# A change to a kernel

A Trainium2 kernel in raw Bass. Each change is traced through the code before it is run; then its result is given, and at the end why.

## The inputs

From the reference program:

~~~python
D_MODEL = 1024
BATCH = 1
SEQ = 1024
DEPTH = 1
DEC_BATCH = 1
DEC_SEQ = 256
PAST_LEN = 128
D_MIX = D_MODEL
HEAD_DIM = 64
D_ATTN = D_MIX // 2
N_HEADS = D_ATTN // HEAD_DIM
N_KV_HEADS = 2
Q_PER_KV = N_HEADS // N_KV_HEADS
D_KV = N_KV_HEADS * HEAD_DIM
D_CONV = D_MIX - D_ATTN
CONV_WIDTH = 31
CONV_PAD = CONV_WIDTH // 2
D_IN = D_ATTN + 2 * D_KV + 2 * D_CONV
N_EXPERTS = 16
CAPACITY_FACTOR = 2
D_EXPERT = D_MODEL
GRID_W = 64
ROPE_THETA = 10000.0
ROPE_AXIS_DIM = HEAD_DIM // 2
Q_BLOCK = 128
EPS = 1e-6
kernel_name = "hybrid_conformer_axialgqa_ec_moe_encoder"
_drawn_inputs = setup_inputs
def setup_inputs(seed: int = 0) -> dict:
    key = jax.random.key(seed)
    ks = jax.random.split(key, 24)
    f32 = jnp.float32
    nrm = lambda k, shape, sc: jax.random.normal(k, shape, f32) * sc
    D = D_MODEL
    return {
        "x_prompt": nrm(ks[0], (BATCH, SEQ, D), 1.0),
        "x_sample": nrm(ks[1], (DEC_BATCH, DEC_SEQ, D), 1.0),
        "c_prompt": nrm(ks[2], (BATCH, D), 1.0),
        "c_sample": nrm(ks[3], (DEC_BATCH, D), 1.0),
        "ada_w": nrm(ks[4], (DEPTH, D, 6 * D), 0.5 * D ** -0.5),
        "ada_b": nrm(ks[5], (DEPTH, 6 * D), 0.02),
        "norm_mix": 1.0 + nrm(ks[6], (DEPTH, D), 0.05),
        "w_in": nrm(ks[7], (DEPTH, D, D_IN), D ** -0.5),
        "q_norm": 1.0 + nrm(ks[8], (DEPTH, HEAD_DIM), 0.05),
        "k_norm": 1.0 + nrm(ks[9], (DEPTH, HEAD_DIM), 0.05),
        "conv_w": nrm(ks[10], (DEPTH, CONV_WIDTH, 1, D_CONV), CONV_WIDTH ** -0.5),
        "conv_b": nrm(ks[11], (DEPTH, D_CONV), 0.02),
        "conv_ln_g": 1.0 + nrm(ks[12], (DEPTH, D_CONV), 0.05),
        "conv_ln_b": nrm(ks[13], (DEPTH, D_CONV), 0.02),
        "w_out": nrm(ks[14], (DEPTH, D_MIX, D), D_MIX ** -0.5),
        "norm_ffn": 1.0 + nrm(ks[15], (DEPTH, D), 0.05),
        "w_router": nrm(ks[16], (DEPTH, D, N_EXPERTS), D ** -0.5),
        "w_gate": nrm(ks[17], (DEPTH, N_EXPERTS, D, D_EXPERT), D ** -0.5),
        "w_up": nrm(ks[18], (DEPTH, N_EXPERTS, D, D_EXPERT), D ** -0.5),
        "w_down": nrm(ks[19], (DEPTH, N_EXPERTS, D_EXPERT, D), D_EXPERT ** -0.5),
    }
def setup_inputs(seed=0):
    import zlib
    import numpy as np
    out = dict(_drawn_inputs(seed))
    spreads = {}
    factors = {'ada_b': 3.94,
     'norm_mix': 6.786,
     'q_norm': 8.0,
     'k_norm': 8.0,
     'conv_b': 8.0,
     'conv_ln_g': 7.046,
     'conv_ln_b': 8.0,
     'norm_ffn': 5.212}
    for name, (base, spread) in spreads.items():
        noise = np.random.default_rng([zlib.crc32(name.encode()), seed]).standard_normal(out[name].shape)
        drawn = base * np.exp(spread * noise) if base else spread * noise
        out[name] = __import__('jax').numpy.asarray(drawn.astype(out[name].dtype))
    for name, factor in factors.items():
        out[name] = (out[name] * factor).astype(out[name].dtype)
    return out
~~~

## The kernel

This version passes the check below. Parts that the changes do not touch are left out, as marked.

~~~python
from contextlib import ExitStack
import numpy as np
import concourse.bass as bass
from concourse import mybir
F32 = mybir.dt.float32
F32R = mybir.dt.float32r
U32 = mybir.dt.uint32
ACT = mybir.ActivationFunctionType
ALU = mybir.AluOpType
AX = mybir.AxisListType
P = 128
D = 1024
KC = D // P
SP_TOK, SS_TOK = 1024, 256
TOK = SP_TOK + SS_TOK
NT = TOK // P
NPAIR = NT // 2
HD = 64
NH = 8
NKV = 2
QPK = NH // NKV
DA = NH * HD
DKV = NKV * HD
DC = D - DA
CC = DC // P
TAPS = 31
# ... lines 27 to 30 left out
CAP_P = 2 * SP_TOK // NE
CAP_S = 2 * SS_TOK // NE
CAP = CAP_P + CAP_S
EPS = 1e-6
LOWEST = -1.0
A_PROMPT = PAD
A_SAMPLE = PAD + SP_TOK + 2 * PAD
# ... lines 38 to 46 stand in the diff
ADA_BLOCKS = 6 * D // ADA_BLOCK
ROW_C, ROW_NMIX, ROW_NFFN, ROW_CB, ROW_LG, ROW_LB, ROW_AB = 0, 16, 24, 32, 36, 40, 44
ROWS = ROW_AB + 48
def encoder_layer(nc, x_p, x_s, c_p, c_s, ada_w, ada_b, norm_mix, w_in, q_norm, k_norm, conv_w, conv_b,
                  ln_g, ln_b, w_out, norm_ffn, w_router, w_gate, w_up, w_down, rope_cos, rope_sin,
                  y_p, y_s):
    xn_p = nc.dram_tensor("xn_prompt", (SP_TOK, D), F32).ap()
# ... lines 54 to 56 left out
    Z1 = small + 16384
    Z2 = Z1 + 81920
    Z3 = Z2 + 93184
    at = {"small": small}
    def put(name, shape, dt, offset):
        return nc.alloc_sbuf_tensor_at(name, shape, dt, offset=offset)
# ... lines 63 to 69 left out
    ones = keep("ones", [P, P])
    cols = keep("cols", [P, ROWS])
    taps = keep("taps", [P, CC, TAPS])
# ... lines 73 to 84 left out
    eps_col = keep("eps_col", [P, 1])
# ... lines 86 to 109 left out
    v_one = put("v_one", [P, NT, NKV, HD + 1], F32, Z2 + 61440)
    a_t = put("a_t", [P, CC, A_ROW], F32, Z2 + 71680)
    junk = put("junk", [P, D], F32, Z3 + 4096)
    qk = [put(f"qk{i}", [P, 10, HD], F32, Z3 + 8192 + 2560 * i) for i in range(2)]
    sq = put("sq", [P, 10, HD], F32, Z3 + 13312)
    rot1 = sq
    rot2 = put("rot2", [P, 10, HD], F32, Z3 + 15872)
# ... lines 117 to 123 stand in the diff
    mix_t = put("mix_t", [P, CC, TOK], F32, Z1 + 57344)
# ... lines 125 to 133 stand in the diff
    h2_t = put("h2_t", [P, KC, 2 * P], F32, Z2 + 65536)
    w_hi = put("w_hi", [P, KC, D], F32R, Z2)
# ... lines 136 to 142 stand in the diff
    aff_s = put("aff_s", [NE, SS_TOK], F32, Z2 + 88064)
    top_p = put("top_p", [NE, 2, CAP_P], F32, Z2 + 89088)
    top_s = put("top_s", [NE, 2, CAP_S], F32, Z2 + 90112)
    idx_p = put("idx_p", [NE, CAP_P], U32, Z2 + 90624)
    idx_s = put("idx_s", [NE, CAP_S], U32, Z2 + 91136)
# ... lines 148 to 160 left out
    with ExitStack() as ctx:
        two = [ctx.enter_context(nc.psum_tensor(f"banks{2 * i}", [P, 2, 512], F32)) for i in range(4)]
        def bank(k):
            return two[k // 2][:, k % 2, :]
        def sem(name):
            return ctx.enter_context(nc.semaphore(name))
# ... lines 167 to 175 left out
        fills_made = sem("fills_made")
# ... lines 177 to 187 left out
        x_squared = sem("x_squared")
# ... lines 189 to 192 left out
        t_free = [sem(f"t_free{i}") for i in range(2)]
# ... lines 194 to 203 left out
        rot1_ready = sem("rot1_ready")
        rot2_ready = sem("rot2_ready")
        rotated = sem("rotated")
        high_ready = sem("high_ready")
# ... lines 208 to 214 stand in the diff
        probs_ready = sem("probs_ready")
        turned = sem("turned")
        turn_bank_free = sem("turn_bank_free")
# ... lines 218 to 222 left out
        mean_ready = sem("mean_ready")
        centred = sem("centred")
        squared = sem("squared")
        var_ready = sem("var_ready")
        root_ready = sem("root_ready")
        inv_ready = sem("inv_ready")
        scaled = sem("scaled")
        conv_out = sem("conv_out")
# ... lines 231 to 282 left out
        n_turns = [0]
# ... lines 284 to 295 left out
        def group(p):
            return 1 if p == NPAIR - 1 else 0
# ... lines 298 to 309 left out
        STEPS = sum(ph[2] for ph in phases)
# ... lines 311 to 317 left out
        def last_tile(i, l, first):
            j, t0, _, s0 = phases[i]
            if first:
# ... lines 321 to 334 stand in the diff
            for r, src, n in ((ROW_C, c_p[0], KC), (ROW_C + KC, c_s[0], KC), (ROW_NMIX, norm_mix[0], KC),
                              (ROW_NFFN, norm_ffn[0], KC), (ROW_CB, conv_b[0], CC), (ROW_LG, ln_g[0], CC),
                              (ROW_LB, ln_b[0], CC), (ROW_AB, ada_b[0], 6 * KC)):
# ... lines 338 to 360 left out
            sp.wait_ge(qkv_ready, 2 * NT - 4)
            for b in range(ADA_FIRST, ADA_BLOCKS):
                i = b - ADA_FIRST
                if i == 1:
                    sp.wait_ge(qkv_ready, 2 * NT)
                if i >= 4:
# ... lines 367 to 372 stand in the diff
            down_view = w_down[0].rearrange("e (k q) (s n) -> e s q k n", q=P, n=MC)
            for p in range(NPAIR):
                if p == 0:
                    sp.wait_ge(conv_out, 3 * CC)
                    sp.wait_ge(out_copied, STEPS + 1)
# ... lines 378 to 391 left out
            sp.wait_ge(mix_ready, NT)
# ... lines 393 to 408 left out
        def _(pool):
            pool.memset(ident[:, :], 0.0).then_inc(ident_made, 1)
            pool.memset(ones[:, :], 1.0).then_inc(fills_made, 1)
            pool.memset(eps_col[:, :], EPS).then_inc(fills_made, 1)
# ... lines 413 to 415 left out
            pool.memset(a_t[:, :, 0:A_PROMPT], 0.0).then_inc(fills_made, 1)
            pool.memset(a_t[:, :, A_PROMPT + SP_TOK:A_SAMPLE], 0.0).then_inc(fills_made, 1)
            pool.memset(a_t[:, :, A_SAMPLE + SS_TOK:A_ROW], 0.0).then_inc(fills_made, 1)
            pool.memset(v_one[:, :, :, HD:HD + 1], 1.0).then_inc(fills_made, 1)
            for q in range(NT):
# ... lines 421 to 424 left out
                pool.tensor_tensor(sq[:, :, :], qk[a][:, :, :], qk[a][:, :, :], ALU.mult).then_inc(sq_ready, 1)
# ... lines 426 to 434 left out
            for n in (n_turns[0] - 2, n_turns[0] - 1):
                pool.wait_ge(t_free[n % 2], n // 2 + 1)
# ... lines 437 to 444 left out
            j0, t0, _, _ = phases[0]
# ... lines 446 to 484 left out
            def expert(e, more):
# ... lines 486 to 495 left out
                pool.indirect_dma_start(y_s[0], bass.IndirectOffsetOnAxis(i_now[0:CAP_S, 3:4], axis=0), ye_s[:, :], None,
                                        compute_op=ALU.add).then_inc(scattered, 16)
# ... lines 498 to 503 left out
        def _(act):
            act.wait_ge(cols_ready, 1)
            act.activation(silu_c[:, :], cols[:, ROW_C:ROW_C + 2 * KC], ACT.Silu).then_inc(silu_ready, 1)
# ... lines 507 to 513 left out
            def square_x(p):
# ... lines 515 to 517 left out
                for a in range(2):
                    if p or a:
                        act.wait_ge(x_squared, 2 * p + a)
                    act.activation(junk[:, :], x_in[:, a, :], ACT.Square, accum_out=ss_x[:, a:a + 1]).then_inc(x_squared, 1)
                act.wait_ge(x_squared, 2 * p + 2)
                act.activation(rt_x[:, :], ss_x[:, :], ACT.Sqrt, scale=1.0 / D, bias=eps_col[:, :]).then_inc(x_root, 1)
            def x_out(p, i):
                n = turn_at["x", p] + i
                act.wait_ge(t_ready[n % 2], n // 2 + 1)
                for c in range(2):
                    k = 2 * i + c
                    last = act.activation(h_t[:, (p + 1) % 2, k, :], bank(n % 2)[:, 256 * c:256 * (c + 1)], ACT.Identity,
                                          scale=a1[:, k, group(p):group(p) + 1],
                                          bias=mod[:, SHIFT1 + k, group(p):group(p) + 1])
                last.then_inc(t_free[n % 2], 1)
# ... lines 533 to 544 left out
            def copies(p, a):
# ... lines 546 to 556 left out
                act.activation(rt_q[:, a, :], ss_q[:, a, :], ACT.Sqrt, scale=1.0 / HD, bias=eps_col[:, :]).then_inc(q_root, 1)
# ... lines 558 to 563 left out
            act.wait_ge(fills_made, 6)
# ... lines 565 to 587 left out
                copies(p, 0)
                copies(p, 1)
            copy_rows(ADA_FIRST)
# ... lines 591 to 598 stand in the diff
            act.sem_inc(turn_bank_free, 2)
            def exponent(n, h, nk):
                act.wait_ge(max_ready, n + 1)
                act.activation(probs[:, h % 2, 0:P * nk], two[h % 2][:, :, :].rearrange("p b n -> p (b n)")[:, 0:P * nk], ACT.Exp,
                               bias=negmax[:, h:h + 1]).then_inc(probs_ready, 1)
            def probs_out(n, h, nk):
                act.wait_ge(weighed, n + 1)
                for half in range(2):
                    act.wait_ge(turned, 2 * n + half + 1)
                    kk = nk // 2
                    act.activation(probs_t[:, kk * half:kk * half + kk, h, :],
                                   bank(4 + half)[:, 0:kk * P].rearrange("p (k q) -> p k q", k=kk), ACT.Copy).then_inc(turn_bank_free, 1)
            def mix_out(step, t, j):
                act.wait_ge(out_turned, step + 1)
# ... lines 613 to 631 stand in the diff
                act.activation(w_hi[:, k, :], w_out_sb[:, k, :], ACT.Copy).then_inc(w_hi_ready, 1)
            exponent(0, 0, phases[0][2])
            for i, (j, t0, nt, s0) in enumerate(phases):
                def soft(l, first, last):
                    n = (l + s0) * QPK
                    nxt_nk = nt if not last else phases[i + 1][2] if i + 1 < len(phases) else None
                    for h in range(QPK):
# ... lines 639 to 645 left out
                if t0 == 0:
                    steps_of(act, nt, soft)
                else:
                    soft(0, True, False)
                    high_weights(4 * j)
                    high_weights(4 * j + 1)
                    soft(1, False, True)
# ... lines 653 to 680 stand in the diff
                if q >= 2:
                    act.wait_ge(xn_stored[a], 16 * (q // 2))
                    act.wait_ge(t2_ready[1], 2 * ((q - 2) // 2) + 2)
                if q:
                    act.wait_ge(x1_recip, q)
                act.activation(xn2[:, a, :], x1[:, a, :], ACT.Square, accum_out=ss_x[:, 0:1]).then_inc(x1_squared, 1)
                act.wait_ge(x1_squared, q + 1)
                act.activation(rt_x[:, 0:1], ss_x[:, 0:1], ACT.Sqrt, scale=1.0 / D, bias=eps_col[:, :]).then_inc(x1_root, 1)
            def h2_out(p):
                if p:
                    act.wait_ge(logits_ready, p)
                for i in range(0, 4, 2):
                    n = 4 * p + i
                    act.wait_ge(t2_ready[n % 2], n // 2 + 1)
                    for c in range(2):
                        k = 2 * i + c
                        last = act.activation(h2_t[:, k, :], bank(4 + n % 2)[:, 256 * c:256 * (c + 1)], ACT.Identity,
                                              scale=a2[:, k, group(p):group(p) + 1],
                                              bias=mod[:, SHIFT2 + k, group(p):group(p) + 1])
# ... lines 700 to 712 left out
            def exp_logits(g, t0, t1):
                act.wait_ge(router_shifted, g + 1)
                act.activation(aff[:, t0:t1, :], aff[:, t0:t1, :], ACT.Exp).then_inc(router_exp, 1)
# ... lines 716 to 721 left out
            def y_out(e, half):
                act.wait_ge(y_turned, 2 * e + half + 1)
                act.sem_inc(act_steps, 1)
                act.activation(ye_p[:, 512 * half:512 * half + 512], bank(6), ACT.Copy,
                               scale=g_top_p[:, bass.ds(e, 1)]).then_inc(ye_ready, 1)
                act.activation(ye_s[:, 512 * half:512 * half + 512], bank(7)[0:CAP_S, :], ACT.Copy,
                               scale=g_top_s[0:CAP_S, bass.ds(e, 1)]).then_inc(ye_ready, 1)
            act.wait_ge(top_ready, 4)
            act.sem_inc(ye_ready, 1)
            with act.Fori(0, NE) as e:
                for m in range(KC):
                    act.wait_ge(gate_ready, e * KC + m + 1)
                    act.activation(sil[:, m % 2, :], bank(m % 2)[:, 0:CAP], ACT.Silu).then_inc(silu_done, 1)
# ... lines 735 to 738 left out
        def _(pe):
# ... lines 740 to 767 left out
            def turn_x(p, i):
                n = turn_at["x", p] + i
                pe.wait_ge(x_normed, 2 * p + 2)
                if n >= 2:
                    pe.wait_ge(t_free[n % 2], n // 2)
# ... lines 773 to 777 left out
            def turn_q(p, a, i):
                n = turn_at["q", p, a] + i
                pe.wait_ge(rotated, 2 * p + a + 1)
                pe.wait_ge(t_free[n % 2], n // 2)
# ... lines 782 to 784 left out
            def project_u(p, i, part):
                if i == 0 and part == 0:
                    for b in range(2):
                        n = turn_at["x", p] + 2 + b
                        pe.wait_ge(t_free[n % 2], n // 2 + 1)
# ... lines 790 to 810 left out
            pe.wait_ge(rows_copied, ADA_FIRST)
# ... lines 812 to 841 left out
            def mod_block2(b):
                i = b - ADA_FIRST
                prior = 1 + (ADA_FIRST - 1 - i % 4) // 3 if i % 4 < 3 else 0
                mod_block(b, ada2[i % 4], (i % 4, prior + i // 4 + 1))
            pe.wait_ge(u_gated, CC * NPAIR)
            mod_block2(ADA_FIRST)
            for a in range(2):
# ... lines 849 to 857 stand in the diff
                pe.wait_ge(diag_ready, 4 * n + 4)
                if n >= 2:
                    pe.wait_ge(gate_rows_copied, n - 1)
                for i in range(4):
# ... lines 862 to 870 stand in the diff
                    pe.wait_ge(probs_ready, n - 1)
                k0 = P * t0
                for c in range(0, P * nk, 512):
                    w = min(512, P * nk - c)
                    for part, ks in enumerate((k_hi, k_lo)):
# ... lines 876 to 878 left out
            def turn_probs(n, h, nk):
                pe.wait_ge(probs_ready, n + 1)
                kk = nk // 2
                for half in range(2):
                    pe.wait_ge(turn_bank_free, 2 * n + half + 1)
# ... lines 884 to 887 left out
            def weigh(n, step, h, j, t0, nk):
# ... lines 889 to 891 left out
                for k in range(nk):
                    last = pe.matmul(bank(6)[:, (HD + 1) * h:(HD + 1) * (h + 1)], probs_t[:, k, h, :], v_one[:, t0 + k, j, :],
                                     start=(k == 0), stop=(k == nk - 1))
                last.then_inc(weighed, 1)
            def turn_out(step):
                pe.wait_ge(out_divided, step + 2)
                pe.wait_ge(out_copied, step + 1)
                for c in range(2):
# ... lines 900 to 919 stand in the diff
            j0, t00, nt0, _ = phases[0]
            scores(0, 0, j0, t00, nt0, first=True)
            scores(1, 1, j0, t00, nt0, first=True)
            for i, (j, t0, nt, s0) in enumerate(phases):
                def attend(l, first, last):
                    step = l + s0
# ... lines 926 to 928 left out
                    for h in range(QPK):
# ... lines 930 to 934 left out
                        if h:
                            weigh(n + h - 1, step, h - 1, j, t0, nt)
                        elif behind is not None:
                            weigh(n - 1, step, QPK - 1, *behind)
                        if h == 2 and behind is not None:
                            turn_out(l + (s0 - 1))
                if t0 == 0:
# ... lines 942 to 960 stand in the diff
                attn, conv = tile_parts(mix_lo, c_lo, q)
                pe.wait_ge(s_lo_ready, q + 1)
                for k in range(KC):
                    high = s_hi[:, q % 2, k, :]
                    low = attn[:, k, :] if k < CC else conv[:, k - CC, :]
                    for i, (s, w) in enumerate(((high, w_hi), (high, w_lo), (low, w_hi))):
# ... lines 967 to 990 left out
            pe.wait_ge(root_ready, 3)
            pe.wait_ge(out_copied, STEPS + 1)
# ... lines 993 to 1027 left out
            pe.wait_ge(mix_gated, NT)
# ... lines 1029 to 1087 left out
        def _(dve):
            dve.wait_ge(cols_turned, 1)
            dve.tensor_copy(cols[:, :], bank(0)[:, 0:ROWS]).then_inc(cols_ready, 1)
            dve.tensor_copy(taps[:, :, :], bank(0)[:, 128:128 + CC * TAPS].rearrange("p (c t) -> p c t", c=CC)).then_inc(cols_ready, 1)
            dve.wait_ge(gains_loaded, 64)
            dve.tensor_scalar(gains[:, 0, :], gains[:, 0, :], HD ** -0.5, None, ALU.mult).then_inc(gains_scaled, 1)
            dve.wait_ge(gains_scaled, 1)
            dve.tensor_scalar(ngains[:, :, :], gains[:, :, :], -1.0, None, ALU.mult).then_inc(gains_scaled, 1)
            dve.wait_ge(gains_scaled, 2)
            for g in range(2):
# ... lines 1098 to 1103 left out
                for b in range(2):
                    dve.tensor_tensor(out_c[:, :, :, b], cos_sb[:, :, :], over_tiles(gain[:, :, b]), ALU.mult).then_inc(tables_ready, 1)
                dve.tensor_tensor(out_s[:, :, :, 0], sin_sb[:, :, :], over_tiles(ngain[:, :, 1]), ALU.mult).then_inc(tables_ready, 1)
                dve.tensor_tensor(out_s[:, :, :, 1], sin_sb[:, :, :], over_tiles(gain[:, :, 0]), ALU.mult).then_inc(tables_ready, 1)
            def norm_x(p):
                dve.wait_ge(x_root, p + 1)
                dve.reciprocal(rs_x[:, :], rt_x[:, :]).then_inc(x_recip, 1)
                dve.wait_ge(x_recip, p + 1)
                for a in range(2):
                    dve.tensor_scalar(x_in[:, a, :], x_in[:, a, :], rs_x[:, a:a + 1], None, ALU.mult).then_inc(x_normed, 1)
            norm_x(0)
            dve.wait_ge(rows_turned, ADA_FIRST)
            dve.wait_ge(cols_ready, 2)
            def mod_cols(c0, c1):
                bias = cols[:, ROW_AB + c0:ROW_AB + c1].unsqueeze(2).to_broadcast([P, c1 - c0, 2])
                dve.tensor_tensor(mod[:, c0:c1, :], bank(7)[:, 2 * c0:2 * c1].rearrange("p (c g) -> p c g", g=2), bias,
                                  ALU.add).then_inc(mod_ready, 1)
            mod_cols(0, GATE1)
            dve.wait_ge(mod_ready, 1)
            def scale_of(out, norm_row, scale_col):
                gain = cols[:, norm_row:norm_row + KC].unsqueeze(2).to_broadcast([P, KC, 2])
                dve.scalar_tensor_tensor(out=out[:, :, :], in0=mod[:, scale_col:scale_col + KC, :], scalar=1.0, in1=gain,
                                         op0=ALU.add, op1=ALU.mult).then_inc(scale_ready, 1)
            scale_of(a1, ROW_NMIX, SCALE1)
            dve.wait_ge(scale_ready, 1)
            def x_out(p, i):
# ... lines 1130 to 1136 left out
                last.then_inc(t_free[n % 2], 1)
            def low_out(p, a, i):
# ... lines 1139 to 1150 left out
                last.then_inc(t_free[n % 2], 1)
            def qk_norm(q):
                a = q % 2
                dve.wait_ge(sq_ready, q + 1)
                dve.tensor_reduce(ss_q[:, a, :], sq[:, :, :], AX.X, ALU.add).then_inc(sq_summed, 1)
                dve.wait_ge(q_root, q + 1)
                dve.reciprocal(rs_q[:, a, :], rt_q[:, a, :]).then_inc(q_recip, 1)
                dve.wait_ge(q_recip, q + 1)
                dve.tensor_tensor(qk[a][:, :, :], qk[a][:, :, :], rs_q[:, a, :].unsqueeze(2).to_broadcast([P, 10, HD]),
                                  ALU.mult).then_inc(q_normed, 1)
                dve.wait_ge(q_normed, q + 1)
                for g, h0, nh in ((0, 0, NH), (1, NH, NKV)):
                    tab = rope_c[:, q % 8, g:g + 1, :].to_broadcast([P, nh, HD])
                    dve.tensor_tensor(rot1[:, h0:h0 + nh, :], qk[a][:, h0:h0 + nh, :], tab, ALU.mult).then_inc(rot1_ready, 1)
                dve.wait_ge(rot1_ready, 2 * q + 2)
                dve.wait_ge(rot2_ready, q + 1)
                dve.tensor_tensor(qk[a][:, :, :], rot1[:, :, :], rot2[:, :, :], ALU.add).then_inc(rotated, 1)
            def gate_u(p, i):
                n = CC * p + i
# ... lines 1170 to 1216 stand in the diff
            scale_of(a2, ROW_NFFN, SCALE2)
            for n in range(4):
                if n >= 2:
                    dve.wait_ge(gate_rows_ready, n - 1)
                for i in range(4):
                    k = GATE1 + 4 * (n % 2) + i
                    dve.tensor_scalar(diag[:, n % 2, i, :], ident[:, :], mod[:, k, n // 2:n // 2 + 1], None, ALU.mult).then_inc(diag_ready, 1)
# ... lines 1224 to 1226 left out
                                  ALU.max, negate=True).then_inc(max_ready, 1)
            def divide(step):
                dve.wait_ge(weighed, step * QPK + 2 * QPK)
                o = bank(6)[:, 0:QPK * (HD + 1)].rearrange("q (h d) -> q h d", h=QPK)
# ... lines 1231 to 1288 stand in the diff
                if q >= 2:
                    dve.wait_ge(y_stored[a], 16 * (q // 2))
                    dve.wait_ge(xn2_ready, q - 1)
                g = group(q // 2)
                dve.tensor_tensor(x1[:, a, :], two[a][:, :, :].rearrange("p b n -> p (b n)"), gate1_row[:, g, :], ALU.mult).then_inc(mix_gated, 1)
            def norm_x1(q):
                a = q % 2
                dve.wait_ge(x1_root, q + 1)
                dve.reciprocal(rs_x[:, 0:1], rt_x[:, 0:1]).then_inc(x1_recip, 1)
                dve.wait_ge(x1_recip, q + 1)
                dve.tensor_scalar(xn2[:, a, :], x1[:, a, :], rs_x[:, 0:1], None, ALU.mult).then_inc(xn2_ready, 1)
# ... lines 1300 to 1311 left out
            def tile_low(q):
                dve.wait_ge(s_hi_ready, q + 1)
                attn, conv = tile_parts(mix_t, c_t, q)
                attn_lo, conv_lo = tile_parts(mix_lo, c_lo, q)
                dve.tensor_tensor(attn_lo, attn, s_hi[:, q % 2, 0:CC, :].bitcast(F32), ALU.subtract)
# ... lines 1317 to 1322 stand in the diff
            tile_low(2)
            norm_x1(0)
            gate_mix(1)
# ... lines 1326 to 1336 left out
            def shift_logits(g, t0, t1):
                dve.wait_ge(logits_turned, g + 1)
                lg = bank(7)[:, NE * t0:NE * t1].rearrange("p (t e) -> p t e", e=NE)
                dve.tensor_reduce(smx[:, 0, t0:t1], lg, AX.X, ALU.max).then_inc(router_max, 1)
# ... lines 1341 to 1343 left out
            def affinities(g, t0, t1):
                dve.wait_ge(router_exp, g + 1)
                dve.tensor_reduce(smx[:, 1, t0:t1], aff[:, t0:t1, :], AX.X, ALU.add).then_inc(router_sum, 1)
                dve.wait_ge(router_sum, g + 1)
                dve.reciprocal(smx[:, 2, t0:t1], smx[:, 1, t0:t1]).then_inc(router_inv, 1)
                dve.wait_ge(router_inv, g + 1)
                dve.tensor_tensor(aff[:, t0:t1, :], aff[:, t0:t1, :], smx[:, 2, t0:t1].unsqueeze(2).to_broadcast([P, t1 - t0, NE]),
                                  ALU.mult).then_inc(aff_ready, 1)
# ... lines 1352 to 1366 left out
            for r in range(CAP_P // 8):
# ... lines 1368 to 1382 left out
                if r == 13:
                    dve.wait_ge(aff_turned, 2)
                    dve.tensor_copy(aff_s[:, :], bank(7)[0:NE, 256:256 + SS_TOK]).then_inc(aff_copied, 1)
# ... lines 1386 to 1400 left out
            def token_out(e, k):
# ... lines 1402 to 1404 left out
                dve.tensor_scalar(xe_t[:, k, CAP_P:CAP], b[:, CAP_P:CAP], a2[:, k, 1:2], mod[:, SHIFT2 + k, 1:2],
                                  ALU.mult, ALU.add).then_inc(x_scaled, 1)
            def expert(e, more):
                for m in range(KC):
                    dve.wait_ge(silu_done, KC * e + m + 1)
                    dve.wait_ge(up_ready, KC * e + m + 1)
                    dve.tensor_tensor(hid[:, m, :], sil[:, m % 2, :], bank(2 + m % 2)[:, 0:CAP], ALU.mult).then_inc(hid_ready, 1)
# ... lines 1412 to 1449 left out
~~~

## The check

Each version is built for the chip and then run in the instruction-level simulator with its race detector on. The run must end, and the outputs must be finite and agree with the reference within bounds. A version can fail by a data race, a semaphore race, a deadlock, NaN or inf, wrong values, a read of memory that it has not written, or a refusal by the build. The simulator fills memory that was never written with NaN and refuses most reads of bytes that still belong to an earlier tile.

## Change 1, to the kernel above

~~~diff
--- before.py
+++ after.py
@@ -38,9 +38,10 @@
 A_LEN = A_SAMPLE + SS_TOK + PAD
 A_ROW = A_LEN + 4
 C_SAMPLE = SP_TOK + 2 * PAD
-C_LEN = C_SAMPLE + SS_TOK
-TAPS_FIRST = 7
-TAPS_STEP = (TAPS - TAPS_FIRST) // (SP_TOK // P)
+SPANS = ((0, SP_TOK // 2), (SP_TOK // 2, SP_TOK // 2), (C_SAMPLE, SS_TOK))
+SPAN = SP_TOK // 2
+STEP_TAPS = (2, 3)
+BEFORE = tuple(TAPS - n * (SP_TOK // P) for n in STEP_TAPS)
 SHIFT1, SCALE1, GATE1, SHIFT2, SCALE2, GATE2 = (i * KC for i in range(6))
 ADA_BLOCK = 512
 ADA_FIRST = 2 * D // ADA_BLOCK
@@ -117,7 +118,7 @@
     sig = put("sig", [P, 2, 2 * P], F32, Z3 + 18432)
     ada2 = [put(f"ada2_{i}", [P, KC, ADA_BLOCK], F32, o) for i, o in enumerate((Z1, Z1 + 32768, Z1 + 49152, Z1 + 65536))]
     diag = put("diag", [P, 2, 4, P], F32, Z1 + 32768)
-    c_t = put("c_t", [P, CC, C_LEN], F32, Z3)
+    c_t = [put(f"c_t{i}", [P, CC, n], F32, Z3 + 8192 * i) for i, (_, n) in enumerate(SPANS)]
     w_out_sb = put("w_out_sb", [P, KC, D], F32, Z1)
     probs = put("probs", [P, 2, SP_TOK], F32, Z1 + 32768)
     probs_t = put("probs_t", [P, KC, QPK, P], F32, Z1 + 40960)
@@ -125,9 +126,9 @@
     q_now = put("q_now", [P, 2, P], F32R, Z1 + 77824)
     out_rows = put("out_rows", [P, QPK, HD], F32, Z1 + 78848)
     rsum = put("rsum", [P, QPK, 1], F32, Z1 + 79872)
-    sq_c = [put(f"sq_c{i}", [P, CC, 512], F32, o) for i, o in enumerate((Z1 + 45056, Z1 + 32768))]
-    rt_c = put("rt_c", [P, 512], F32, Z1 + 53248)
-    rs_c = put("rs_c", [P, 512], F32, Z1 + 55296)
+    sq_c = [put(f"sq_c{i}", [P, CC, SPANS[i][1]], F32, o) for i, o in enumerate((Z1 + 16384, Z1 + 45056, Z2 + 88064))]
+    rt_c = [put(f"rt_c{i}", [P, SPAN], F32, o) for i, o in enumerate((Z1 + 24576, Z1 + 53248))]
+    rs_c = [put(f"rs_c{i}", [P, SPAN], F32, o) for i, o in enumerate((Z1 + 26624, Z1 + 55296))]
     x_again = put("x_again", [P, 2, D], F32, Z1 + 32768)
     x1 = put("x1", [P, 2, D], F32, Z1 + 40960)
     xn2 = put("xn2", [P, 2, D], F32, Z1 + 49152)
@@ -136,7 +137,7 @@
     w_lo = put("w_lo", [P, KC, D], F32R, Z1)
     s_hi = put("s_hi", [P, 2, KC, P], F32R, Z2 + 73728)
     mix_lo = put("mix_lo", [P, CC, TOK], F32R, Z1 + 57344)
-    c_lo = put("c_lo", [P, CC, C_LEN], F32R, Z3)
+    c_lo = [put(f"c_lo{i}", [P, CC, n], F32R, Z3 + 8192 * i) for i, (_, n) in enumerate(SPANS)]
     logits_t = put("logits_t", [NE, TOK], F32, Z2 + 81920)
     aff = put("aff", [P, NT, NE], F32, Z2 + 87040)
     aff_p = put("aff_p", [NE, SP_TOK], F32, Z1 + 77824)
@@ -208,7 +209,7 @@
         diag_ready = sem("diag_ready")
         gate_rows_ready = sem("gate_rows_ready")
         gate_rows_copied = sem("gate_rows_copied")
-        conv_done = [sem(f"conv_done{c}") for c in range(CC)]
+        conv_done = [[sem(f"conv_done{s}_{c}") for c in range(CC)] for s in range(len(SPANS))]
         q_copied = sem("q_copied")
         scores_ready = sem("scores_ready")
         max_ready = sem("max_ready")
@@ -321,14 +322,11 @@
                 pj, pt0, pnt, _ = phases[i - 1]
                 return s0 - 1, pt0 + pnt - 1, pj
             return l + (s0 - 1), l + (t0 - 1), j
-        SPANS = ((0, 512), (512, 512), (C_SAMPLE, SS_TOK))
-        MEAN_BANK = (1, 1, 0)
-        VAR_BANK = (3, 1, 2)
+        MEAN_BANK = (0, 1, 3)
+        VAR_BANK = (1, 1, 3)
         def tile_parts(t_mix, t_c, q):
-            o = C_SAMPLE + P * (q % 2) if group(q // 2) else P * q
-            return t_mix[:, :, P * q:P * (q + 1)], t_c[:, :, o:o + P]
-        def conv_slices(c, k):
-            return a_t[:, c, k:k + C_LEN]
+            o = P * (q % (SPAN // P))
+            return t_mix[:, :, P * q:P * (q + 1)], t_c[q // (SPAN // P)][:, :, o:o + P]
         block = ctx.enter_context(nc.Block())
         @block.sync
         def _(sp):
@@ -367,6 +365,7 @@
                     sp.wait_ge(rows_ready, b - 3)
                 sp.dma_start(ada2[i % 4][:, :, :], ada_view[b]).then_inc(ada_loaded[i % 4], 16)
             sp.wait_ge(rows_ready, ADA_FIRST + 5)
+            sp.wait_ge(conv_out, CC)
             sp.dma_start(w_out_sb[:, :, :], w_out[0].rearrange("(k q) n -> q k n", q=P)).then_inc(w_out_loaded, 16)
             gate_view = w_gate[0].rearrange("e (k q) (s n) -> e s q k n", q=P, n=MC)
             up_view = w_up[0].rearrange("e (k q) (s n) -> e s q k n", q=P, n=MC)
@@ -591,8 +590,30 @@
             for a in range(2):
                 for i in range(3):
                     high_out(NPAIR - 1, a, i)
+            def squares(s):
+                n = SPANS[s][1]
+                for c in range(CC):
+                    act.wait_ge(centred, CC * s + c + 1)
+                    act.activation(sq_c[s][:, c, :], c_t[s][:, c, :], ACT.Square).then_inc(squared, 1)
+            def root(s):
+                n = SPANS[s][1]
+                act.wait_ge(var_ready, s + 1)
+                if s == 2:
+                    act.wait_ge(inv_ready, s)
+                act.activation(rt_c[min(s, 1)][:, 0:n], bank(VAR_BANK[s])[:, 0:n], ACT.Sqrt, scale=1.0 / DC, bias=eps_col[:, :]).then_inc(root_ready, 1)
+            def silu_span(s):
+                for c in range(CC):
+                    act.wait_ge(scaled, CC * s + c + 1)
+                    act.activation(c_t[s][:, c, :], c_t[s][:, c, :], ACT.Silu, scale=cols[:, ROW_LG + c:ROW_LG + c + 1],
+                                   bias=cols[:, ROW_LB + c:ROW_LB + c + 1]).then_inc(conv_out, 1)
             for b in range(ADA_FIRST + 1, ADA_BLOCKS):
                 copy_rows(b)
+                if b == ADA_FIRST + 3:
+                    squares(0)
+                if b == ADA_FIRST + 4:
+                    root(0)
+                if b == ADA_FIRST + 6:
+                    silu_span(0)
             for n in range(4):
                 act.wait_ge(gate_rows_ready, n + 1)
                 act.activation(gate1_row[:, n // 2, 512 * (n % 2):512 * (n % 2) + 512], bank(2 + n % 2), ACT.Copy).then_inc(gate_rows_copied, 1)
@@ -613,19 +634,6 @@
                 act.sem_inc(act_steps, 1)
                 act.activation(mix_t[:, 2 * j:2 * j + 2, bass.ds(t * P, P)], bank(7)[:, 0:2 * P].rearrange("p (c q) -> p c q", c=2),
                                ACT.Copy).then_inc(out_copied, 1)
-            def squares(s):
-                o, n = SPANS[s]
-                if s == 2:
-                    act.wait_ge(var_ready, 1)
-                for c in range(CC):
-                    act.wait_ge(centred, CC * s + c + 1)
-                    act.activation(sq_c[s % 2][:, c, 0:n], c_t[:, c, o:o + n], ACT.Square).then_inc(squared, 1)
-            def root(s):
-                n = SPANS[s][1]
-                act.wait_ge(var_ready, s + 1)
-                if s:
-                    act.wait_ge(inv_ready, s)
-                act.activation(rt_c[:, 0:n], bank(VAR_BANK[s])[:, 0:n], ACT.Sqrt, scale=1.0 / DC, bias=eps_col[:, :]).then_inc(root_ready, 1)
             def high_weights(k):
                 act.wait_ge(w_out_loaded, 16)
                 act.wait_ge(q_copied, SP_TOK // P * NKV * QPK)
@@ -653,28 +661,23 @@
                     high_weights(4 * j + 2)
                     high_weights(4 * j + 3)
                     if j == 0:
-                        squares(0)
-            root(0)
+                        squares(1)
             mix_out(*last_tile(len(phases) - 1, phases[-1][2], False))
-            squares(1)
+            root(1)
             squares(2)
-            root(1)
             root(2)
-            for s, (o, n) in enumerate(SPANS):
-                for c in range(CC):
-                    act.wait_ge(scaled, CC * s + c + 1)
-                    act.activation(c_t[:, c, o:o + n], c_t[:, c, o:o + n], ACT.Silu, scale=cols[:, ROW_LG + c:ROW_LG + c + 1],
-                                   bias=cols[:, ROW_LB + c:ROW_LB + c + 1]).then_inc(conv_out, 1)
             def tile_high(q):
                 if q >= 2:
                     act.wait_ge(mix_ready, q - 1)
                 act.wait_ge(out_copied, STEPS + 1)
-                act.wait_ge(conv_out, CC * (q // 4 + 1))
+                act.wait_ge(conv_out, CC * (q // (SPAN // P) + 1))
                 attn, conv = tile_parts(mix_t, c_t, q)
                 act.activation(s_hi[:, q % 2, 0:CC, :], attn, ACT.Copy)
                 act.activation(s_hi[:, q % 2, CC:KC, :], conv, ACT.Copy).then_inc(s_hi_ready, 1)
             tile_high(0)
             tile_high(1)
+            silu_span(1)
+            silu_span(2)
             def norm2(q):
                 a = q % 2
                 act.wait_ge(x1_ready, q + 1)
@@ -849,9 +852,26 @@
                 for i in range(3):
                     turn_q(NPAIR - 1, a, i)
             pe.wait_ge(qkv_copied, 2 * NT)
+            def mean(s):
+                for c in range(CC):
+                    pe.wait_ge(conv_done[s][c], TAPS)
+                    last = pe.matmul(bank(MEAN_BANK[s])[:, 0:SPANS[s][1]], ones[:, :], c_t[s][:, c, :], start=(c == 0), stop=(c == CC - 1))
+                last.then_inc(mean_ready, 1)
+            def variance(s):
+                pe.wait_ge(squared, CC * (s + 1))
+                for c in range(CC):
+                    last = pe.matmul(bank(VAR_BANK[s])[:, 0:SPANS[s][1]], ones[:, :], sq_c[s][:, c, :], start=(c == 0), stop=(c == CC - 1))
+                last.then_inc(var_ready, 1)
+            last_turn = n_turns[0] - 1
             for b in range(ADA_FIRST + 1, ADA_BLOCKS):
                 mod_block2(b)
                 mod_turn(b - 1)
+                if b == ADA_FIRST + 2:
+                    for n in (last_turn - 1, last_turn):
+                        pe.wait_ge(t_free[n % 2], n // 2 + 1)
+                    mean(0)
+                if b == ADA_FIRST + 4:
+                    variance(0)
             mod_turn(ADA_BLOCKS - 1)
             pe.wait_ge(rows_copied, ADA_BLOCKS)
             for n in range(4):
@@ -862,9 +882,8 @@
                     last = pe.matmul(bank(2 + n % 2)[:, P * i:P * (i + 1)], ones[:, :], diag[:, n % 2, i, :], start=True, stop=True)
                 last.then_inc(gate_rows_ready, 1)
             pe.wait_ge(gate_rows_copied, 4)
-            last_turn = n_turns[0] - 1
-            for n in (last_turn - 1, last_turn):
-                pe.wait_ge(t_free[n % 2], n // 2 + 1)
+            pe.wait_ge(centred, CC)
+            pe.wait_ge(root_ready, 1)
             def scores(n, h, j, t0, nk, first=False):
                 pe.wait_ge(q_copied, n + 1)
                 if not first:
@@ -900,20 +919,6 @@
                     last = pe.transpose(bank(7)[:, P * c:P * (c + 1)],
                                         out_rows[:, 2 * c:2 * c + 2, :].rearrange("q h d -> q (h d)"), ident[:, :])
                 last.then_inc(out_turned, 1)
-            def mean(s):
-                o, n = SPANS[s]
-                if s:
-                    pe.wait_ge(centred, CC * s)
-                for c in range(CC):
-                    pe.wait_ge(conv_done[c], TAPS)
-                    last = pe.matmul(bank(MEAN_BANK[s])[:, 0:n], ones[:, :], c_t[:, c, o:o + n], start=(c == 0), stop=(c == CC - 1))
-                last.then_inc(mean_ready, 1)
-            def variance(s):
-                n = SPANS[s][1]
-                pe.wait_ge(squared, CC * (s + 1))
-                for c in range(CC):
-                    last = pe.matmul(bank(VAR_BANK[s])[:, 0:n], ones[:, :], sq_c[s % 2][:, c, 0:n], start=(c == 0), stop=(c == CC - 1))
-                last.then_inc(var_ready, 1)
             pe.sem_inc(weighed, QPK)
             pe.sem_inc(out_divided, 1)
             pe.sem_inc(out_copied, 1)
@@ -942,19 +947,18 @@
                     steps_of(pe, nt, attend)
                 elif j == 0:
                     attend(0, True, False)
-                    mean(0)
+                    pe.wait_ge(probs_ready, s0 * QPK)
+                    mean(1)
                     attend(1, False, True)
-                    mean(1)
+                    mean(2)
                 else:
                     attend(0, True, False)
-                    variance(0)
+                    variance(1)
                     attend(1, False, True)
             weigh(HEADS_ALL - 1, STEPS - 1, QPK - 1, *phases[-1][0:3])
+            turn_out(STEPS - 1)
+            variance(2)
             pe.wait_ge(probs_ready, HEADS_ALL)
-            mean(2)
-            turn_out(STEPS - 1)
-            variance(1)
-            variance(2)
             def project_out(q, half):
                 if q >= 2:
                     pe.wait_ge(mix_gated, q - 1)
@@ -1170,47 +1174,86 @@
                 dve.wait_ge(sig_ready, n + 1)
                 dve.tensor_tensor(a_t[:, i, a_cols(p):a_cols(p) + 2 * P], bank(2 + n % 2)[:, 0:256], sig[:, n % 2, :],
                                   ALU.mult).then_inc(u_gated, 1)
+            def tap(s, c, k):
+                o, n = SPANS[s]
+                if isinstance(k, int) and k == 0:
+                    dve.tensor_scalar(c_t[s][:, c, :], a_t[:, c, o:o + n], taps[:, c, 0:1], cols[:, ROW_CB + c:ROW_CB + c + 1],
+                                      ALU.mult, ALU.add).then_inc(conv_done[s][c], 1)
+                else:
+                    dve.wait_ge(conv_done[s][c], k)
+                    dve.scalar_tensor_tensor(out=c_t[s][:, c, :], in0=a_t[:, c, bass.ds(k + o, n)], scalar=taps[:, c, bass.ds(k, 1)],
+                                             in1=c_t[s][:, c, :], op0=ALU.mult, op1=ALU.add).then_inc(conv_done[s][c], 1)
+            def some_taps(s, first, last):
+                for i in range(first, last):
+                    tap(s, i % CC, i // CC)
+            def beside(p, first, last):
+                half = TAPS * CC // 2
+                if p >= NPAIR - 2:
+                    some_taps(0, half * (p - NPAIR + 2) + first, half * (p - NPAIR + 2) + last)
             x_out(0, 1)
             x_out(0, 3)
             for p in range(NPAIR):
                 if p + 1 < NPAIR:
                     norm_x(p + 1)
+                if p == NPAIR - 2:
+                    dve.wait_ge(x_squared, NT)
+                    dve.wait_ge(fills_made, 6)
                 gate_u(p, 0)
+                beside(p, 0, 8)
                 if p:
                     for i in range(3):
                         low_out(p - 1, 0, i)
+                beside(p, 8, 14)
                 gate_u(p, 1)
+                beside(p, 14, 22)
                 if p:
                     low_out(p - 1, 1, 0)
                     low_out(p - 1, 1, 1)
+                beside(p, 22, 26)
                 gate_u(p, 2)
                 if p:
                     low_out(p - 1, 1, 2)
+                beside(p, 26, 36)
                 if p + 1 < NPAIR:
                     x_out(p + 1, 1)
                 gate_u(p, 3)
+                beside(p, 36, 40)
                 if p + 1 < NPAIR:
                     x_out(p + 1, 3)
+                beside(p, 40, 48)
                 qk_norm(2 * p)
+                beside(p, 48, 58)
                 qk_norm(2 * p + 1)
+                beside(p, 58, 62)
             for a in range(2):
                 for i in range(3):
                     low_out(NPAIR - 1, a, i)
+            def centre(s):
+                dve.wait_ge(mean_ready, s + 1)
+                for c in range(CC):
+                    dve.scalar_tensor_tensor(out=c_t[s][:, c, :], in0=bank(MEAN_BANK[s])[:, 0:SPANS[s][1]], scalar=-1.0 / DC,
+                                             in1=c_t[s][:, c, :], op0=ALU.mult, op1=ALU.add).then_inc(centred, 1)
+            def scale_span(s):
+                n = SPANS[s][1]
+                dve.wait_ge(root_ready, s + 1)
+                if s == 2:
+                    dve.wait_ge(scaled, CC * s)
+                rt, rs = rt_c[min(s, 1)], rs_c[min(s, 1)]
+                dve.reciprocal(rs[:, 0:n], rt[:, 0:n]).then_inc(inv_ready, 1)
+                dve.wait_ge(inv_ready, s + 1)
+                dve.wait_ge(squared, CC * (s + 1))
+                for c in range(CC):
+                    dve.tensor_tensor(c_t[s][:, c, :], c_t[s][:, c, :], rs[:, 0:n], ALU.mult).then_inc(scaled, 1)
             dve.wait_ge(u_gated, CC * NPAIR)
-            dve.wait_ge(fills_made, 6)
-            def tap(c, k, n):
-                dve.wait_ge(conv_done[c], n)
-                dve.scalar_tensor_tensor(out=c_t[:, c, :], in0=a_t[:, c, bass.ds(k, C_LEN)], scalar=taps[:, c, bass.ds(k, 1)],
-                                         in1=c_t[:, c, :], op0=ALU.mult, op1=ALU.add).then_inc(conv_done[c], 1)
             dve.wait_ge(rotated, NT)
             n = n_turns[0] - 1
             dve.wait_ge(t_ready[n % 2], n // 2 + 1)
-            for c in range(CC):
-                dve.tensor_scalar(c_t[:, c, :], conv_slices(c, 0), taps[:, c, 0:1], cols[:, ROW_CB + c:ROW_CB + c + 1],
-                                  ALU.mult, ALU.add).then_inc(conv_done[c], 1)
-            for k in range(1, TAPS_FIRST):
-                for c in range(CC):
-                    tap(c, k, k)
+            some_taps(1, 0, 20)
+            centre(0)
+            some_taps(1, 20, 44)
+            scale_span(0)
+            some_taps(1, 44, CC * BEFORE[0])
+            some_taps(2, 0, CC * BEFORE[1])
             dve.wait_ge(rows_turned, ADA_BLOCKS)
             mod_cols(GATE1, 6 * KC)
             dve.wait_ge(mod_ready, 2)
@@ -1231,58 +1274,38 @@
                 dve.reciprocal(rsum[:, :, :], o[:, :, HD:HD + 1]).then_inc(sums_inverted, 1)
                 dve.wait_ge(sums_inverted, step + 1)
                 dve.tensor_tensor(out_rows[:, :, :], o[:, :, 0:HD], rsum[:, :, :].to_broadcast([P, QPK, HD]), ALU.mult).then_inc(out_divided, 1)
-            def centre(s):
-                o, n = SPANS[s]
-                dve.wait_ge(mean_ready, s + 1)
-                for c in range(CC):
-                    dve.wait_ge(conv_done[c], TAPS)
-                    dve.scalar_tensor_tensor(out=c_t[:, c, o:o + n], in0=bank(MEAN_BANK[s])[:, 0:n], scalar=-1.0 / DC,
-                                             in1=c_t[:, c, o:o + n], op0=ALU.mult, op1=ALU.add).then_inc(centred, 1)
             maximum(0, 0, phases[0][2])
             maximum(1, 1, phases[0][2])
             for i, (j, t0, nt, s0) in enumerate(phases):
-                chunks = (2 * j, 2 * j + 1) if t0 == 0 else ()
                 def between(l, first, last):
                     n = (l + s0) * QPK
                     nxt_nk = nt if not last else phases[i + 1][2] if i + 1 < len(phases) else None
-                    def some(m):
-                        for c in chunks:
-                            k = l * TAPS_STEP + (TAPS_FIRST + m)
-                            tap(c, k, k)
+                    def step_tap(m):
+                        if t0 == 0 and m < STEP_TAPS[j]:
+                            for c in range(CC):
+                                tap(j + 1, c, l * STEP_TAPS[j] + (BEFORE[j] + m))
                     maximum(n + 2, 2, nt)
                     if not (first and i == 0):
                         divide(l + (s0 - 1))
-                    some(0)
+                    step_tap(0)
                     maximum(n + 3, 3, nt)
-                    some(1)
+                    step_tap(1)
                     if nxt_nk is not None:
                         maximum(n + 4, 0, nxt_nk)
-                    some(2)
+                    step_tap(2)
                     if nxt_nk is not None:
                         maximum(n + 5, 1, nxt_nk)
                 if t0 == 0:
                     steps_of(dve, nt, between)
                 elif j == 0:
                     between(0, True, False)
-                    centre(0)
+                    centre(1)
                     between(1, False, True)
-                    centre(1)
+                    centre(2)
                 else:
                     between(0, True, False)
                     between(1, False, True)
             divide(STEPS - 1)
-            centre(2)
-            for s in range(len(SPANS)):
-                n = SPANS[s][1]
-                o = SPANS[s][0]
-                dve.wait_ge(root_ready, s + 1)
-                if s:
-                    dve.wait_ge(scaled, CC * s)
-                dve.reciprocal(rs_c[:, 0:n], rt_c[:, 0:n]).then_inc(inv_ready, 1)
-                dve.wait_ge(inv_ready, s + 1)
-                dve.wait_ge(squared, CC * (s + 1))
-                for c in range(CC):
-                    dve.tensor_tensor(c_t[:, c, o:o + n], c_t[:, c, o:o + n], rs_c[:, 0:n], ALU.mult).then_inc(scaled, 1)
             def gate_mix(q):
                 a = q % 2
                 dve.wait_ge(mix_ready, q + 1)
@@ -1317,6 +1340,8 @@
                 dve.tensor_tensor(conv_lo, conv, s_hi[:, q % 2, CC:KC, :].bitcast(F32), ALU.subtract).then_inc(s_lo_ready, 1)
             tile_low(0)
             tile_low(1)
+            scale_span(1)
+            scale_span(2)
             dve.wait_ge(gate_rows_copied, 4)
             dve.wait_ge(scale_ready, 2)
             gate_mix(0)
~~~

### Trace

1. The diff, hunk by hunk.
 - Constants: `SPANS` becomes (0,512), (512,512), (1054,256), and `STEP_TAPS=(2,3)`. `BEFORE` is (31-16, 31-24) = (15, 7).
 - Buffers: `c_t` and `c_lo` become three tiles at Z3, Z3+8192 and Z3+16384. `sq_c` becomes three tiles, and `rt_c` and `rs_c` become two each.
 - Semaphores: `conv_done` grows from 4 to 12.
 - Banks: `MEAN_BANK=(0,1,3)`, `VAR_BANK=(1,1,3)`. `tile_parts` indexes by span.
 - SP: a wait on `conv_out` >= CC before the `w_out_sb` load.
 - ACT: `squares(0)`, `root(0)` and `silu_span(0)` move among `copy_rows`. `squares(1)` sits in the sample phase. The tail is `root(1)`, `squares(2)`, `root(2)`, `tile_high(0)`, `tile_high(1)`, `silu_span(1)`, `silu_span(2)`.
 - PE: `mean(0)` and `variance(0)` among the mod blocks; waits on `centred` and `root_ready` before scores; the other means and variances are moved.
 - DVE: span 0 taps beside pairs 3 and 4, `centre` and `scale_span` split, and `scale_span(1)`, `scale_span(2)` placed after `tile_low(1)`.

2. Tap counts. For span 0, `half` = 62, and the ranges 0-8, 8-14, 14-22, 22-26, 26-36, 36-40, 40-48, 48-58, 58-62 are contiguous, run twice: 124 = 31*4. For span 1, 60 taps come first (k = 0..14), then k = 2l+15+m for l = 0..7, ending at 30. For span 2, 28 come first (k = 0..6), then 3l+7+m, also ending at 30. Every `conv_done` reaches 31.

3. Reads of `a_t`. Span 1 at k=30 reads columns 542..1053. Span 2 starts at 1054 = A_SAMPLE-15 and at k=30 ends before 1340 = A_LEN. Both are in bounds.

4. Does span 0 read `a_t` too early? At p=3 the first tap follows `gate_u(3,0)`, so pairs 0 to 2 have been issued. Tokens 512 and up are needed from k=16, flat index 64, which falls in p=4. At p=3 only pairs 0 and 1 matter (columns up to 526). `gate_u(3,0)` waits `sig_ready` 13; the line by which ACT protects `sig` reuse is not printed, so that link rests there. The pool fills are covered by `fills_made` >= 6, the number of printed increments (ones, eps, three for `a_t`, `v_one`).

5. Span 0 bytes: Z3..Z3+8192. `junk` is Z3+4096..8192, closed by `dve.wait_ge(x_squared, NT)`. The owner of the first 4096 bytes is in left-out lines. Spans 1 and 2 overlay `qk`, `sq`, `rot2` and `sig`; the kept waits `rotated` >= NT and `t_ready` stand before their first tap, and `sig` is last read by DVE before that.

6. PSUM in the early part. `mean(0)` in bank 0 and `variance(0)` in bank 1 follow `t_free` for both last turns. The scores that follow wait `centred` >= 4 and `root_ready` >= 1, which cover the reads of both banks. The bank of `mod_block` is not printed.

7. Does the ada section cycle? ADA_FIRST=4. PE at b=6 issues `mean(0)`; DVE `centre(0)` needs only that and its own taps. ACT squares after `copy_rows(7)`, which needs PE block 7. PE `variance(0)` comes after block 8 and turn 7. ACT `root(0)` follows `copy_rows(8)`, whose block 8 precedes the variance. DVE `scale_span(0)` needs root 1, and `silu_span(0)` needs `scaled` 4. SP issues all ada loads before its new wait on `conv_out`. This part advances. It leaves `inv_ready` = 1, `root_ready` = 1, `squared` = 4, `conv_out` = 4.

8. `w_out_sb` covers Z1..Z1+32768, over `sq_c0`, `rt_c0` and `rs_c0` (16384..28672). `conv_out` >= 4 implies `scaled` 4, the reciprocal, root 0 and variance 0. Closed.

9. Sample phases. Scores with nk=2 write 256 columns, banks 0 and 2. `mean(1)` uses bank 1 after `probs_ready` >= s0*QPK, so all prompt exponents have read banks 1 and 3. `variance(1)` waits `squared` 8, which implies `centred` 8, so bank 1 has been read. `mean(2)` and `variance(2)` share bank 3 in the same way. `sq_c1` at Z1+45056 lies over `probs_t` k>=2, unused when nk=2. `sq_c2` at Z2+88064 lies in `a_t`, whose taps are finished. PE reaches `variance(1)`, making `var_ready` = 2.

10. The ACT tail, by value. `root(1)`: `var_ready` >= 2 holds and s=1 has no `inv_ready` wait, so `root_ready` = 2. `squares(2)`: `centred` 12 comes from `centre(2)`, which DVE issues after `between(1)` of the j=0 sample phase; it proceeds and `squared` = 12. PE `variance(2)` gives `var_ready` = 3. `root(2)` then meets `if s == 2: act.wait_ge(inv_ready, s)`, that is `inv_ready` >= 2.

11. Who makes `inv_ready` 2? The only increment shown after the change is the reciprocal in `scale_span`; `scale_span(0)` gave 1. The next call, `scale_span(1)`, stands on DVE after `tile_low(0)` and `tile_low(1)`. `tile_low(0)` begins with `dve.wait_ge(s_hi_ready, q + 1)`, 1 for q=0. The increment is in `tile_high(0)`, which ACT issues after `root(2)`.

12. Could order on a queue let ACT pass the wait? The Trainium skill's PSUM page states that the ScalarE and VectorE queues are strict FIFO, so `tile_high(0)` stays behind ACT's wait and the `scale_span(1)` reciprocal stays behind DVE's. Could left-out lines add an increment? The removed code waited `inv_ready` >= s for s = 1 and 2 with one reciprocal per span to guard reuse of `rt_c`. A hidden pre-increment would void that guard, and none is shown. The cycle is: ACT `root(2)` needs DVE `scale_span(1)`, which follows `tile_low(0)`, which needs ACT `tile_high(0)`, which follows `root(2)`.

13. The rest waits as well. PE stops at `pe.wait_ge(root_ready, 3)` with the value 2, and SP at `conv_out` >= 12 with the value 4. Neither can raise `inv_ready`.

14. Weighing. The overlays and banks traced in steps 4 to 9 close on printed waits, apart from the owner of Z3..Z3+4096, the `sig` guard and the `mod_block` bank, which are only unseen. The cycle of step 12 holds on every schedule and needs no timing. The run is expected to stop after attention, with ACT at `inv_ready` >= 2 and DVE at `s_hi_ready` >= 1.

Verdict before the run: it deadlocks (chance of passing: 3 in 100).

### Result

The version deadlocked.

~~~text
DeadlockException: Deadlock detected!
simulate(): machine quiescent with 11 timeline(s) still parked — deadlock:
  Core 0: DVE waits for ACT, ACT waits for DVE.
  The program has branches, so an instruction said to be still to come may never run.
  Core 0: DVE is stuck at I-6454 (TensorTensor, kernel.py:1339): s_hi_ready (Sem182) is 0 and must be >= 1. ACT I-1532 (Activation, kernel.py:676) would add 1, but comes 3 instructions after I-1528, where ACT is stuck; 9 more instructions would add to it.
  Core 0: ACT is stuck at I-1528 (Activation, kernel.py:603): inv_ready (Sem177) is 1 and must be >= 2. DVE I-6460 (Reciprocal, kernel.py:1242) would add 1, but comes 4 instructions after I-6454, where DVE is stuck; 1 more instruction would add to it.
  Core 0: PL is stuck at I-609 (EventSemaphore, just before kernel.py:469): x_reloaded (Sem184) is 0 and must be >= 16. SP I-204 (DMACopy, kernel.py:379) would add 16, but comes 1 instruction after I-203, where SP is stuck; 4 more instructions would add to it.
  Core 0: SP is stuck at I-
~~~

## Trying a fix

Step 12 found this cycle: ACT stuck in `root(2)` with `inv_ready` 1 below 2, DVE in `tile_low(0)` with `s_hi_ready` 0 below 1. Moving `root(2)` behind `tile_high(1)` frees both and keeps the `rt_c[1]` guard. The message is cut at SP.

~~~diff
--- before.py
+++ after.py
@@ -666,5 +666,4 @@
             root(1)
             squares(2)
-            root(2)
             def tile_high(q):
                 if q >= 2:
@@ -677,4 +676,5 @@
             tile_high(0)
             tile_high(1)
+            root(2)
             silu_span(1)
             silu_span(2)
~~~

`tile_high(0)` and `tile_high(1)` need only `out_copied` and `conv_out` 4, both from earlier ACT work. DVE then reaches `scale_span(1)`, raises `inv_ready` to 2, and `root(2)` supplies `root_ready` 3 to PE and `scale_span(2)`. Counts and space are unchanged. The remaining risk is a hidden race in parts that rest on left-out lines, such as the `mod_block` bank and the first bytes at Z3. Passing is likely. Chance of passing: 82 in 100.

The patched version passed the check.

The run confirms that the moved `root(2)` ends the wait cycle without a race or wrong values in the simulator; it was not run on a chip. The patch cures the fault and keeps the `rt_c[1]` guard. It gives up issuing `root(2)` ahead of the two `tile_high` calls. The forecast's "both from earlier ACT work" is not exact: one count of `out_copied` comes from PE's `pe.sem_inc(out_copied, 1)`. No second place to mend shows.

## Why change 1 failed

The deciding rule is that an engine does not pass its own unmet wait, so an increment that stands behind such a wait cannot come until that wait is met. The PSUM page's strict FIFO for ScalarE and VectorE supports it, so a chip should hang too (inferred, not run).

Before the change `root` also waited for `inv_ready`, but DVE ran all three reciprocals in one loop ahead of `tile_low(0)`, so ACT always got its increment.

The trace in hindsight. The verdict before the run was right. Steps 10 to 12 decided it, and the message confirms the two waits that step 14 names.

Step 13 gives where PE and SP stop; the message names SP as stuck but is cut before its semaphore, and the printed part does not reach PE, so those two waits are likely, not shown. Steps 4, 5 and 6 left open the `sig` guard, the owner of Z3..Z3+4096 and the bank of `mod_block`; step 9 rests on a phase order not printed. The patched version leaves those parts as they were and passed the simulator, so none was a fault for the check.

To carry over. When a change moves one engine's work behind a handshake with another engine, list the increments that move with it, and check that the other engine does not wait for one of them before making its side of that handshake. A buffer-reuse wait that was harmless in the old order can close the cycle.
